# A change to a kernel

A Trainium2 kernel in raw Bass. Each change is traced through the code before it is run; then its result is given, and at the end why.

## The inputs

From the reference program:

~~~python
D_MODEL = 1024
BATCH = 1
SEQ = 512
DEPTH = 1
DEC_BATCH = 8
DEC_SEQ = 4
PAST_LEN = 1024
PAGE_SIZE = 128
D_MIX = D_MODEL
D_A = D_MIX // 4
G_A = 4
GD_A = D_A // G_A
CHUNK = 128
HEAD_DIM = 64
H_B = (D_MIX - D_A) // HEAD_DIM
D_B = H_B * HEAD_DIM
D_IN = 2 * D_A + 3 * D_B
DILATED = ((128, 1), (512, 4), (2048, 16))
WIN_MAX = max(w for w, _ in DILATED)
QBLK = 128
ROT_DIM = HEAD_DIM // 4
ROPE_THETA = 500000.0
PEER_HEADS = 8
N_KEYS = 128
N_EXPERTS = N_KEYS * N_KEYS
D_KEY = 256
DK_HALF = D_KEY // 2
TOPK = 16
TOK_BLK = 256
EPS = 1e-6
NEG = -1e30
kernel_name = "hybrid_gmlp_dilated_peer_step"
_drawn_inputs = setup_inputs
def setup_inputs(seed: int = 0) -> dict:
    key = jax.random.key(seed)
    ks = jax.random.split(key, 20)
    buf = min(WIN_MAX, PAST_LEN)
    f32 = jnp.float32
    nrm = lambda k, shape, sc: jax.random.normal(k, shape, f32) * sc
    return {
        "x_prompt": nrm(ks[0], (BATCH, SEQ, D_MODEL), 1.0),
        "x_sample": nrm(ks[1], (DEC_BATCH, DEC_SEQ, D_MODEL), 1.0),
        "cache_k_win": nrm(ks[2], (DEPTH, DEC_BATCH, buf, H_B, HEAD_DIM), 1.0),
        "cache_v_win": nrm(ks[3], (DEPTH, DEC_BATCH, buf, H_B, HEAD_DIM), 1.0),
        "attn_norm": 1.0 + nrm(ks[4], (DEPTH, D_MODEL), 0.02),
        "w_in": nrm(ks[5], (DEPTH, D_MODEL, D_IN), D_MODEL ** -0.5),
        "ln_v_g": 1.0 + nrm(ks[6], (DEPTH, D_A), 0.02),
        "ln_v_b": nrm(ks[7], (DEPTH, D_A), 0.02),
        "w_s": nrm(ks[8], (DEPTH, G_A, CHUNK, CHUNK), CHUNK ** -0.5),
        "b_s": 1.0 + nrm(ks[9], (DEPTH, G_A, CHUNK), 0.1),
        "w_out": nrm(ks[10], (DEPTH, D_MIX, D_MODEL), D_MIX ** -0.5),
        "ffn_norm": 1.0 + nrm(ks[11], (DEPTH, D_MODEL), 0.02),
        "peer_w_q": nrm(ks[12], (DEPTH, D_MODEL, PEER_HEADS * D_KEY), D_MODEL ** -0.5),
        "peer_sub_keys": nrm(ks[13], (DEPTH, PEER_HEADS, 2, N_KEYS, DK_HALF), DK_HALF ** -0.5),
        "peer_u": nrm(ks[14], (DEPTH, N_EXPERTS, D_MODEL), D_MODEL ** -0.5),
        "peer_v": nrm(ks[15], (DEPTH, N_EXPERTS, D_MODEL), 0.25),
        "final_norm": 1.0 + nrm(ks[16], (D_MODEL,), 0.02),
    }
def setup_inputs(seed=0):
    import zlib
    import numpy as np
    out = dict(_drawn_inputs(seed))
    spreads = {}
    factors = {'attn_norm': 2.829,
     'ln_v_g': 19.484,
     'ln_v_b': 20.205,
     'ffn_norm': 9.695,
     'final_norm': 23.367}
    for name, (base, spread) in spreads.items():
        noise = np.random.default_rng([zlib.crc32(name.encode()), seed]).standard_normal(out[name].shape)
        drawn = base * np.exp(spread * noise) if base else spread * noise
        out[name] = __import__('jax').numpy.asarray(drawn.astype(out[name].dtype))
    for name, factor in factors.items():
        out[name] = (out[name] * factor).astype(out[name].dtype)
    return out
~~~

## The kernel

This version passes the check below. Parts that the changes do not touch are left out, as marked.

~~~python
import math
from contextlib import ExitStack
import numpy as np
import concourse.bass as bass
from concourse import mybir
from concourse.alu_op_type import AluOpType as ALU
ACT = mybir.ActivationFunctionType
AX = mybir.AxisListType
F32 = mybir.dt.float32
U32 = mybir.dt.uint32
P = 128
D = 1024
KD = D // P
SEQ = 512
NB, NS = 8, 4
NSAMP = NB * NS
PAST = 1024
DA, DB, NH, HD = 256, 768, 12, 64
# ... lines 19 to 21 left out
TILES = [(t * P, P) for t in range(SEQ // P)] + [(SEQ, NSAMP)]
NT = len(TILES)
SAMP = NT - 1
HALF = DB // 2
CHUNKS = [("uv", 0, 2 * DA)] + [(n, 2 * DA + i * DB + j * HALF, HALF)
# ... lines 27 to 36 left out
CG, NCG = 32, 3
OUT_COLS = ((0, 192), (192, 384), (384, 512))
GROWS = SROWS // NCG
HEADS = 8
NKEYS = 128
# ... lines 42 to 48 stand in the diff
STEPS = [HEADS] * (NT - 1) + [HEADS // GROUPS]
FIRST = [sum(STEPS[:t]) for t in range(NT)]
NSTEP = sum(STEPS)
DOTS_FIRST, DOTS_PROJ = 12, 75
# ... lines 53 to 59 stand in the diff
          y_p, y_s, k_p, v_p, k_s, v_s, gv_s):
    ctx = ExitStack()
    with ctx:
        def sb(name, n, dt=F32):
            return ctx.enter_context(nc.sbuf_tensor(name, [P, n], dt))
        def sem(name):
            return ctx.enter_context(nc.semaphore(name))
# ... lines 67 to 70 left out
        area_v = sb("area_v", 6400)
        area_c = sb("area_c", 3328)
        def cut(area, a, *dims):
            n = math.prod(dims)
            v = area[:, a:a + n]
            if len(dims) == 2:
                v = v.rearrange("p (a b) -> p a b", a=dims[0])
            if len(dims) == 3:
                v = v.rearrange("p (a b c) -> p a b c", a=dims[0], b=dims[1])
            return v
# ... lines 81 to 99 left out
        v_ring = u_ring + [cut(area_r, s * D, D) for s in range(VR - UR)]
# ... lines 101 to 106 left out
        x_tile = [x_first] + [cut(area_x, t * D, D) for t in range(1, NT)]
# ... lines 108 to 122 left out
        OROWS = (NCG - 1) * CG + GROWS
# ... lines 124 to 132 left out
        lngb = cut(area_c, 1408, 2, DA)
        w_s = cut(area_c, 1920, GA * P)
        tril = cut(area_c, 2432, P)
        rope_ab = cut(area_c, 2560, 2 * 192)
        rope = cut(area_c, 2944, NT * 32)
        w_sb = cut(area_c, 3104, GA * NSAMP)
        w_s32 = cut(area_c, 3232, GA * NS)
# ... lines 140 to 147 stand in the diff
        den = cut(area_v, (NT + 1) * D, NSTEP)
        eid_samp = cut(area_c, 3072, SLOTS)
        gate_samp = cut(area_c, 3200, SLOTS)
        gain = sb("gain", D)
        gain_col = sb("gain_col", 2 * KD)
        ident = sb("ident", P)
        iota = sb("iota", TOPK)
        small = sb("small", 24)
        eps = sb("eps", 1)
        att = sb("att", 2 * SR * 4)
        s_left = sb("s_left", 2 * NKEYS)
        tops_all = sb("tops", SLOTS)
        tops = tops_all[:].rearrange("p (h k) -> p h k", h=HEADS)
# ... lines 161 to 168 stand in the diff
        hid = [hid_two[:, s * SLOTS:(s + 1) * SLOTS] for s in range(2)]
        val = [rt[:, c * TOPK:(c + 1) * TOPK] for c in range(2)]
# ... lines 171 to 181 left out
        bank = [ctx.enter_context(nc.psum_tensor(f"bank{i}", [P, 2, 512], F32)) for i in range(4)]
        def half(i):
            return bank[i // 2][:, i % 2, :]
        def wide(i, n):
            return bank[i].rearrange("p a b -> p (a b)")[:, 0:n]
        acc = bank[0]
# ... lines 188 to 197 left out
        k_out, v_out, y_out = sem("k_out"), sem("v_out"), sem("y_out")
# ... lines 199 to 207 left out
                                                              sem("summed_up"), sem("normed"))
        p_turned, pT_ready, pv_done, att_ready = sem("p_turned"), sem("pT_ready"), sem("pv_done"), sem("att_ready")
# ... lines 210 to 216 stand in the diff
        u_landed = [sem(f"u_landed{s}") for s in range(UR)]
        v_landed = [sem(f"v_landed{s}") for s in range(VR)]
        x_landed = [sem(f"x_landed{s}") for s in range(XR)]
        x_free, hid_ready, bent_ready, col_ready, diag_ready = (sem("x_free"), sem("hid_ready"), sem("bent_ready"),
                                                                sem("col_ready"), sem("diag_ready"))
# ... lines 222 to 233 stand in the diff
        NC = len(CHUNKS)
        UNITS = [(c, 0) for c in range(NC)] + [(c, t) for c in range(NC) for t in range(1, NT)]
# ... lines 236 to 259 left out
        ATT, GROUP = [], []
# ... lines 261 to 278 left out
        def span(u):
            return (P, (u[1] + 1) * P) if u[0] != "s" else (NCG * CG, SCOLS)
# ... lines 281 to 284 left out
        def score_psum(u, n):
# ... lines 286 to 292 stand in the diff
        BY_DVE = [h * TOPK + j for h in range(HEADS - JOBS_AHEAD) for j in (4, 5, 9, 10)]
# ... lines 294 to 328 left out
        def wait_apart(engine, what, value):
            engine.wait_ge(what, value)
            engine.sem_inc(passed, 1)
# ... lines 332 to 336 left out
        def _(sp):
            def load_x(t):
                a, n = TILES[t]
                src = x_p[a:a + n, :] if t < SAMP else x_s
                sp.dma_start(x_tile[t][0:n, :], src).then_inc(x_in[t], 16)
            def load_w(m):
                s = piece(m)
                _, a, n = CHUNKS[m % NC]
                sp.dma_start(cut(area_w, s * PIECE, KD * n), w_in[:, KD * a:KD * (a + n)]).then_inc(w_in_sem[s], 16)
            def load_w_o(i):
                sp.dma_start(w_o_half[i], w_out[:, i * KD // 2:(i + 1) * KD // 2, :]).then_inc(w_out_in[i], 16)
# ... lines 348 to 359 left out
            part = KD // 2 * CHUNKS[0][2]
# ... lines 361 to 458 left out
        def _(pe):
            pe.wait_ge(ident_in, 16)
            def turn(out, src, n):
                return pe.transpose(out, src, ident[0:n, 0:n])
# ... lines 463 to 465 left out
            def turn_h(t):
# ... lines 467 to 475 left out
                for k in range(KD):
                    mm = turn(bank[b][:, k // 4, (k % 4) * P:(k % 4) * P + n], src[0:n, k * P:(k + 1) * P], n)
                mm.then_inc(h_turned, 1)
            def turn_qk(i):
# ... lines 480 to 485 left out
                for j in range(3):
                    mm = turn(half(4 + i % 2)[:, j * P:j * P + n], src[0:n, j * P:(j + 1) * P], n)
                mm.then_inc(qk_turned, 1)
            def mix(t):
# ... lines 490 to 494 left out
                for g in range(GA):
                    lhs = w_s[:, g * P:(g + 1) * P] if t < SAMP else w_sb[0:n, g * NSAMP:(g + 1) * NSAMP]
                    mm = pe.matmul(half(6 + t % 2)[0:n, g * HD:(g + 1) * HD], lhs, vn[0:n, t, g * HD:(g + 1) * HD],
                                   start=True, stop=True)
                mm.then_inc(mixed_done, 1)
            def project(u):
# ... lines 501 to 516 left out
                for k in range(KD):
                    if u == 0 and k == KD // 2:
                        pe.wait_ge(w_in_sem[0], 16)
                    if grouped(t):
                        cols = DA if c == 0 else P
                        for g in range(w // cols):
                            mm = pe.matmul(out_half(u)[CG * g:CG * g + n, 0:cols], featT[:, k, a:a + n],
                                           w_now[:, k, g * cols:(g + 1) * cols], start=(k == 0), stop=(k == KD - 1))
                    else:
                        mm = pe.matmul(out_half(u)[0:n, 0:w], featT[:, k, a:a + n], w_now[:, k, 0:w],
                                       start=(k == 0), stop=(k == KD - 1))
                mm.then_inc(proj_done, 1)
            def turn_gated(t):
# ... lines 530 to 533 left out
                for k in range(2):
                    mm = turn(half(6 + t % 2)[:, k * P:k * P + n], u_tok[0:n, t, k * P:(k + 1) * P], n)
                mm.then_inc(g_turned, 1)
            def scores(u):
# ... lines 538 to 541 left out
                elif u >= 2:
                    pe.wait_ge(masked, u - 1)
                if not sample:
                    h, t = unit
                    r0, pr = HD * (h % 2), h // 2
                    n = (t + 1) * P
                    mm = pe.matmul(score_psum(u, n), qT[r0:r0 + HD, pr, t * P:(t + 1) * P], kT[r0:r0 + HD, pr, 0:n],
# ... lines 549 to 557 stand in the diff
                                        (CK, SCOLS, kT[:, :, SEQ:TOK])):
                        for i in range(2):
                            for g in range(NCG):
                                pr = 2 * g + i
                                mm = pe.matmul(wide(0, D)[CG * g:CG * g + CG, lo:hi],
                                               q_blk[b % 2][:, pr * CG:(pr + 1) * CG],
                                               src[:, pr, :], start=(i == 0), stop=(i == 1))
                mm.then_inc(scored, 1)
            def turn_probs(u):
# ... lines 567 to 573 left out
                for j, a in enumerate(range(0, n, P)):
                    w = min(P, n - a)
                    if ATT[u][0] != "s":
                        mm = turn(half(4 + u % 2)[0:w, j * r:(j + 1) * r], score_of(u)[0:r, a:a + w], r)
                    else:
                        rows = ident[0:r, 0:r].rearrange("p (g w) -> p g w", w=CG)[:, :, 0:GROWS]
                        out = half(4 + u % 2)[0:w, j * SROWS:(j + 1) * SROWS].rearrange("p (g w) -> p g w", w=GROWS)
                        mm = pe.matmul(out, score_of(u)[0:r, a:a + w], rows, start=True, stop=True)
                mm.then_inc(p_turned, 1)
            def outputs(us):
# ... lines 584 to 588 left out
                if unit[0] != "s":
                    t = unit[1]
                    for j in range(t + 1):
                        for u in us:
                            h = ATT[u][0]
                            r0 = HD * (h % 2)
                            mm = pe.matmul(half(6 + u % 2)[r0:r0 + HD, 0:P], v_tok[:, j, h * HD:(h + 1) * HD],
                                           prob_of(u)[:, j * P:(j + 1) * P], start=(j == 0), stop=(j == t))
                            if j == t and u == us[0]:
                                mm.then_inc(pv_done, 1)
                else:
                    b = unit[1]
                    pe.wait_ge(vc_in[b % 2], 16 * (1 + b % 2) * (b // 2 + 1))
                    for j in range(CK // P + 1):
# ... lines 603 to 610 left out
                        for g in range(NCG):
                            rows = CG if g < NCG - 1 else GROWS
                            a = j * SROWS + g * GROWS
                            mm = pe.matmul(out[CG * g:CG * g + rows, 0:DB // NCG], prob_of(u)[0:nk, a:a + rows],
                                           v[:, g * (DB // NCG):(g + 1) * (DB // NCG)], start=(j == 0), stop=new)
                mm.then_inc(pv_done, 1)
            def turn_outputs(u):
                pe.wait_ge(o_copied, ATT[u][1] + 1)
                for c in range(2):
                    mm = turn(half(6 + u % 2)[:, c * OROWS:(c + 1) * OROWS], o_stage[0:OROWS, c * P:(c + 1) * P], OROWS)
# ... lines 621 to 634 left out
            def turn_pair(g):
# ... lines 636 to 638 left out
                for j, u in enumerate(GROUP[g]):
                    turn(half(4 + g % 2)[:, j * P:(j + 1) * P], score_of(u)[:, 0:P], P).then_inc(p_turned, 1)
            def output_pair(g):
# ... lines 642 to 644 left out
                for j, u in enumerate(GROUP[g]):
                    h = ATT[u][0]
                    pe.matmul(half(6 + g % 2)[HD * j:HD * j + HD, 0:P], v_tok[:, 0, h * HD:(h + 1) * HD],
                              prob_of(u), start=True, stop=True).then_inc(pv_done, 1)
            def project_first(k):
# ... lines 650 to 654 left out
                for c in range(2):
                    mm = pe.matmul(half(2 + c), featT[:, k, 0:P], w_o_half[k // m][:, k % m, c * 512:(c + 1) * 512],
                                   start=(k == 0), stop=(k == KD - 1))
                    if k == KD - 1:
                        mm.then_inc(out_done, 1)
# ... lines 660 to 670 left out
            def project_out(t, c, tokens=0):
                a, n = TILES[t]
                v = 2 * t + c
                if v >= 2:
                    pe.wait_ge(x2_ready, v - 1)
                ps = half(4 + c)
                def w(k, lo, hi):
                    return w_o_cols[c][:, k, lo - c * 512:hi - c * 512]
                for k in range(KD):
                    if k == KD // 2:
                        weigh_first(tokens)
                    if t < SAMP:
                        mm = pe.matmul(ps[0:n, :], featT[:, k, a:a + n], w(k, c * 512, (c + 1) * 512),
                                       start=(k == 0), stop=False)
                    else:
                        for g, (lo, hi) in enumerate(OUT_COLS):
                            pe.matmul(ps[CG * g:CG * g + n, 0:hi - lo], featT[:, k, a:a + n],
                                      w(k, c * 512 + lo, c * 512 + hi), start=(k == 0), stop=False)
                pe.wait_ge(x_in[t], 32)
                for g, (lo, hi) in enumerate(OUT_COLS if t == SAMP else ((0, 512),)):
                    mm = pe.matmul(ps[CG * g:CG * g + n, 0:hi - lo], ident[0:n, 0:n],
                                   x_tile[t][0:n, c * 512 + lo:c * 512 + hi], start=False, stop=True)
                mm.then_inc(out_done, 1)
# ... lines 694 to 701 stand in the diff
                src = xn_tile[t] if t > 0 else x_tile[0]
                if t > 0:
                    pe.wait_ge(xn_ready, t + 1)
                for i in range(2):
# ... lines 706 to 710 left out
                    for k in range(4):
                        f = (i * 4 + k) * P
                        mm = turn(half(6 + i)[:, k * P:k * P + n], src[0:n, f:f + P], n)
                    mm.then_inc(xn_turned, 1)
            def queries(i, tokens=0):
                for c in range(2):
                    half_queries(i, c, tokens)
            def half_queries(i, c, tokens=0):
                h = JOBS[i][0]
                a, n = job_tokens(i)
                w = wq_first[h] if i < HEADS else wq_ring[(i - HEADS) % 3]
                if i < HEADS:
                    pe.wait_ge(wq_in[h], 16)
                else:
                    pe.wait_ge(wq_again[(i - HEADS) % 3], 16 * ((i - HEADS) // 3 + 1))
                if i >= 1:
                    pe.wait_ge(q_copied[c], i)
                for k in range(KD):
                    mm = pe.matmul(half(4 + c)[:, 0:n], w[:, k, c * P:(c + 1) * P], featT[:, k, a:a + n],
                                   start=(k == 0), stop=(k == KD - 1))
                    if k == KD - 1:
                        mm.then_inc(q_done[c], 1)
                    if k % 4 == 3:
                        weigh_first(tokens)
            def key_scores(i):
# ... lines 736 to 739 left out
                for t in ts:
# ... lines 741 to 744 left out
                    for c in range(2):
                        col = q_col_first[c] if i < HEADS else q_col_rest[c][:, a - first:a - first + n]
# ... lines 747 to 758 stand in the diff
                    pe.wait_ge(acc_read, t)
                for c in range(2):
# ... lines 761 to 773 stand in the diff
                pe.wait_ge(x_landed[s], 16 * (i // XR + 1))
                pe.wait_ge(diag_ready, by_pe(i) + 1)
                for c in range(2):
                    mm = pe.matmul(acc[0:n, c, :], diag[by_pe(i) % DG][:, 0:n], x_ring[s][:, D + c * 512:D + (c + 1) * 512],
                                   start=(i == 0), stop=False, skip_group_check=True)
                mm.then_inc(x_free, 1)
# ... lines 780 to 826 left out
            attend(NG0, NG)
# ... lines 828 to 852 stand in the diff
                else:
# ... lines 854 to 867 left out
        def _(act):
            def copy(out, src, scale=1.0):
                return nc.scalar.activation(out, src, ACT.Copy, scale=scale)
# ... lines 871 to 892 left out
            def copy_qkT(i):
# ... lines 894 to 899 left out
                copy(dst[:, b:b + 3, a:a + n], src).then_inc(qkT_ready, 1)
# ... lines 901 to 1019 left out
            def store_heads(u):
                h, t = ATT[u]
                r0 = HD * (h % 2)
                act.wait_ge(pv_done, u + 1)
                copy(featT[r0:r0 + HD, 2 + h // 2, t * P:(t + 1) * P],
                     half(6 + u % 2)[r0:r0 + HD, 0:P]).then_inc(att_ready, 1)
# ... lines 1026 to 1033 left out
            def copy_xnT(t):
                a, n = TILES[t]
                for i in range(2):
                    act.wait_ge(xn_turned, 2 * t + i + 1)
                    src = half(6 + i).rearrange("p (k n) -> p k n", k=4)[:, :, 0:n]
                    copy(featT[:, 4 * i:4 * i + 4, a:a + n], src).then_inc(xnT_ready, 1)
# ... lines 1040 to 1042 left out
            def copy_half_q(i, c):
# ... lines 1044 to 1048 left out
                copy(dst, half(4 + c)[:, 0:n]).then_inc(q_copied[c], 1)
            def copy_s(i):
                h, ts = JOBS[i]
                for t in ts:
# ... lines 1053 to 1055 left out
                    copy(s_of(t, h), half(6 + k % 2)[0:TILES[t][1], 0:2 * NKEYS], scale).then_inc(s_ready, 1)
# ... lines 1057 to 1070 left out
                nc.scalar.activation(tops[:, h, :], tops[:, h, :], ACT.Exp,
                                     accum_out=den[:, k - HEADS:k - HEADS + 1]).then_inc(head_exped, 1)
# ... lines 1073 to 1084 stand in the diff
                g = gate[:, j:j + 1] if t < SAMP else gate_grp[:, j:j + 1]
                act.wait_ge(hid_ready, i + 1)
                nc.scalar.activation(bent[:, j:j + 1], hid[t % 2][:, j:j + 1], ACT.Gelu).then_inc(bent_ready, 1)
# ... lines 1088 to 1092 left out
                copy(w_col[:, j:j + 1], g, bent[:, j:j + 1]).then_inc(col_ready, 1)
                if i in BY_DVE:
                    return
                if by_pe(i) >= DG:
                    act.wait_ge(x_free, by_pe(i) - DG + 1)
                act.wait_ge(col_ready, i + 1)
                copy(diag[by_pe(i) % DG][:, 0:TILES[t][1]], eye, w_col[:, j:j + 1]).then_inc(diag_ready, 1)
# ... lines 1100 to 1106 stand in the diff
                copy(x_tile[t][0:n, :], acc[0:n].rearrange("p a b -> p (a b)")).then_inc(acc_read, 1)
            def square_y(t):
# ... lines 1109 to 1137 left out
            act.wait_ge(xn_ready, 1)
# ... lines 1139 to 1150 left out
            for u in range(NC, len(UNITS) + 2):
# ... lines 1152 to 1155 left out
                        root_ln(t)
                for i in TURN_AT.get(u, ()):
# ... lines 1158 to 1187 stand in the diff
            read_sum(0)
            for g in range(GROUPS):
                ins = copy(eye_samp[CG * g:CG * (g + 1), :], ident[CG * g:CG * (g + 1), CG * g:CG * (g + 1)])
# ... lines 1191 to 1211 left out
        def _(dve):
# ... lines 1213 to 1227 left out
            def invert_first():
                dve.wait_ge(squared, 1)
                then(vec.reciprocal(rstd[:, 0:1], rms[:, 0:1]))
                vec.tensor_scalar(rstd_q, rstd[:, 0:1], HD ** -0.5, None, ALU.mult).then_inc(h_ready, 1)
            def set_x_first():
                dve.wait_ge(squared2, 1)
                scaled_norm(0, x_cur, x_tile[0]).then_inc(xn_ready, 1)
            def norm_h(t):
                n = TILES[t][1]
                dve.wait_ge(squared, t + 1)
                scaled_norm(t, h_stage[t][0:n, :], x_tile[t][0:n, :]).then_inc(h_ready, 1)
# ... lines 1239 to 1244 left out
            def ln_apply(t):
# ... lines 1246 to 1252 left out
                vec.tensor_tensor(v, v, lngb[0:n, 1, :], ALU.add).then_inc(vn_ready, 1)
            def rotate(i, u):
# ... lines 1255 to 1266 left out
                vec.tensor_tensor(xr[:, :, 0:16], ab[:, 0], ab[:, 1], ALU.add).then_inc(roped, 1)
            def rotate_three(c, u):
# ... lines 1269 to 1278 left out
                vec.tensor_tensor(xr[:, :, :, 0:16], by_cos, by_sin, ALU.add).then_inc(roped, 3)
            def gate_u(t):
# ... lines 1281 to 1283 left out
                out = half(6 + t % 2)[0:n, 0:DA]
                ps = out.rearrange("p (g d) -> p g d", g=GA)
                then(vec.tensor_tensor(ps, ps, bs[0:n, b0:b0 + GA].unsqueeze(2).to_broadcast([n, GA, HD]), ALU.add))
# ... lines 1287 to 1294 stand in the diff
                dve.wait_ge(scored, u + 1)
                if u >= SR:
                    dve.wait_ge(p_turned, u - SR + 1)
                def negated(out, scores, counts, least):
                    return vec.tensor_tensor_reduce(out=out, in0=scores, in1=counts, scale=-1.0, scalar=3e38,
                                                    op0=ALU.add, op1=ALU.min, accum_out=least)
# ... lines 1301 to 1307 left out
            def normalise(u):
# ... lines 1309 to 1315 left out
                vec.tensor_scalar(score_of(u)[0:r, 0:n], score_of(u)[0:r, 0:n], st[0:r, 3:4], None,
                                  ALU.mult).then_inc(normed, 1)
# ... lines 1318 to 1327 left out
            def norm_x2(t):
                n = TILES[t][1]
                dve.wait_ge(squared2, t + 1)
                scaled_norm(t, xn_tile[t][0:n, :], x_tile[t][0:n, :]).then_inc(xn_ready, 1)
            def add_x(t):
                n = TILES[t][1]
                for c in range(2):
                    dve.wait_ge(out_done, 2 * t + c + 1)
                    xh = x_tile[t][0:n, c * 512:(c + 1) * 512]
                    vec.tensor_tensor(xh, xh, half(2 + c)[0:n, :], ALU.add).then_inc(x2_ready, 1)
            def route(k):
# ... lines 1339 to 1404 left out
                vec.tensor_reduce(picks[0:n], hot[0:n], AX.X, ALU.add).then_inc(route_link, 1)
                yield
                linked(12)
                def number(dst):
                    return vec.scalar_tensor_tensor(out=dst, in0=pick[0][0:n, :], scalar=float(NKEYS), in1=pick[1][0:n, :],
                                                    op0=ALU.mult, op1=ALU.add)
                if t == 0:
                    e = top[0:n, :]
# ... lines 1413 to 1419 stand in the diff
                else:
                    number(eid_samp[0:n, h * TOPK:(h + 1) * TOPK]).then_inc(eid_samp_ready, 1)
            def to_groups(dst, src):
                m = SLOTS // GROUPS
                for g in range(GROUPS):
                    ins = vec.tensor_copy(dst[g * NSAMP:(g + 1) * NSAMP, 0:m], src[0:NSAMP, g * m:(g + 1) * m])
# ... lines 1426 to 1435 left out
            def finish_head(k):
# ... lines 1437 to 1440 left out
                    dve.wait_ge(col_ready, (k - 2 * HEADS + 1) * TOPK)
# ... lines 1442 to 1450 stand in the diff
                ins = to_groups(eid[:, a:a + NSAMP], eid_samp)
                then(ins)
                dve.sem_inc(eid_ready, STEPS[SAMP])
            def set_x(t):
                if t >= 1:
                    dve.wait_ge(u_free, UR + SLOTS)
                if t >= 2:
                    dve.wait_ge(hid_ready, X_END[t - 1])
                if t < SAMP:
                    ins = vec.tensor_copy(x_cur, xn_tile[t])
                else:
                    for g in range(GROUPS):
                        ins = vec.tensor_copy(x_cur[g * NSAMP:(g + 1) * NSAMP, :], xn_tile[t][0:NSAMP, :])
                then(ins)
            def routings(ks):
                for k in ks:
                    yield from route(k)
                    yield
            def go_on(links, n=HEADS * NT * LINKS):
                for _ in range(n):
                    if next(links, SLOTS) == SLOTS:
                        break
            made_dots = [0]
            def dots_to(end):
                while made_dots[0] < end:
# ... lines 1476 to 1479 left out
                    vec.tensor_tensor_reduce(out=u_ring[s], in0=u_ring[s], in1=x_cur, scale=1.0, scalar=0.0,
                                             op0=ALU.mult, op1=ALU.add,
                                             accum_out=hid[0][:, i:i + 1]).then_inc(u_free, 1)
            def dot(t, j):
# ... lines 1484 to 1487 left out
                vec.tensor_tensor_reduce(out=u, in0=u, in1=x_cur, scale=1.0, scalar=0.0, op0=ALU.mult, op1=ALU.add,
                                         accum_out=hid[t % 2][:, j:j + 1]).then_inc(hid_ready, 1)
            def add_rows(i):
                s, k, x = x_slot(i), BY_DVE.index(i), x_tile[1]
                dve.wait_ge(col_ready, i + 1)
                if k >= 1:
# ... lines 1494 to 1499 stand in the diff
            def finish_y(t):
                n = TILES[t][1]
                s, y = rstd[0:n, t:t + 1], x_tile[t][0:n, :]
# ... lines 1503 to 1505 left out
                vec.scalar_tensor_tensor(out=y, in0=sum_of(t), scalar=s, in1=gain[0:n, :],
                                         op0=ALU.mult, op1=ALU.mult).then_inc(y_ready, 1)
# ... lines 1508 to 1515 left out
            vec.tensor_tensor(w3, w3, tril.unsqueeze(1).to_broadcast([P, GA, P]), ALU.mult).then_inc(ws_ready, 1)
# ... lines 1517 to 1530 left out
            vec.tensor_tensor(
# ... lines 1532 to 1534 left out
                ALU.mult).then_inc(wsb_ready, 1)
            add_x(0)
            for i in range(2):
                dve.wait_ge(xn_turned, i + 1)
                scale_turned(half(6 + i), 4 * i, 1).then_inc(xnT_ready, 1)
            dve.wait_ge(gain_in, 32)
            set_x_first()
            dve.wait_ge(xn_ready, 1)
# ... lines 1543 to 1545 left out
            dve.sem_inc(u_free, UR)
            links = route(1)
# ... lines 1548 to 1551 left out
            for u in range(NC, len(UNITS)):
# ... lines 1553 to 1564 left out
                if u - NC in ROUTE_PROJ:
                    go_on(links)
                    links = route(ROUTE_PROJ[u - NC])
# ... lines 1568 to 1574 left out
            for s in range(2):
                vec.memset(q_blk[s], 0.0).then_inc(qz, 1)
            links = [iter(())]
            def experts_between(i, j):
# ... lines 1579 to 1582 left out
                if j == 1 and i - NG0 == TOPS_ATT:
                    go_on(links[0])
                    finish_gates(0)
                for _ in range(dots_in_group(i, j)):
                    dots_to(min(made_dots[0] + 1, SLOTS))
                    go_on(links[0], 1)
# ... lines 1589 to 1602 stand in the diff
                for h in range(STEPS[t]):
                    g = FIRST[t] + h
                    ks = ROUTE_STEP.get(g, [])
                    links = routings(ks)
# ... lines 1607 to 1625 left out
        def _(pool):
# ... lines 1627 to 1645 left out
            def gather(ring, s, table, where, landed):
                nc.gpsimd.indirect_dma_start(
                    out=ring[s], out_offset=None, in_=table,
                    in_offset=bass.IndirectOffsetOnAxis(ap=where, axis=0)).then_inc(landed[s], 16)
            single = uv_tab.rearrange("e (two d) -> (e two) d", two=2)
            def gather_u(i):
                if i % TOPK == 0:
# ... lines 1653 to 1673 stand in the diff
                    else:
                        pool.wait_ge(x_free, by_pe(i - XR) + 1)
                a = (t % 2) * SLOTS + j
# ... lines 1677 to 1683 stand in the diff
                    gather_both(t, j)
# ... lines 1685 to 1687 left out
def shape_tables():
    r = np.arange(P)
    ident = np.eye(P, dtype=np.float32)
# ... lines 1691 to 1749 left out
~~~

## The check

Each version is built for the chip and then run in the instruction-level simulator with its race detector on. The run must end, and the outputs must be finite and agree with the reference within bounds. A version can fail by a data race, a semaphore race, a deadlock, NaN or inf, wrong values, a read of memory that it has not written, or a refusal by the build. The simulator fills memory that was never written with NaN and refuses most reads of bytes that still belong to an earlier tile.

## Change 1, to the kernel above

~~~diff
--- before.py
+++ after.py
@@ -42,7 +42,7 @@
 TOPK = 16
 SLOTS = HEADS * TOPK
 UR, VR, XR = 6, 12, 6
-DG = 4
+DG, DG_FIRST = 4, 8
 RING = 3
 GROUPS = P // NSAMP
 LINKS = 12
@@ -53,7 +53,11 @@
 ROUTE_PROJ = {1: 2, 7: 3, 13: 4, 20: 5}
 ROUTE_ATT = {1: 6, 7: 7}
 ROUTE_STEP = {g: [g + 2] for g in range(8, 24)} | {g: [2 * g - 22, 2 * g - 21] for g in range(24, 31)}
-TOPS_ATT, EID_SAMPLE = 15, 5
+TOPS_ATT = 15
+ROW_PE = 4
+NORM_ROW = {20: 1, 36: 2, 51: 3, 58: 4}
+SET_ROW = 62
+ROUTE_ROW = {88: HEADS, 103: HEADS + 1}
 JOBS_AHEAD = 3
 def build(nc, x_p, x_s, k_cache, v_cache, gains, gain_cols, w_in, ln_gb, w_sT, b_sT, w_out, w_q, keysT, uv_tab,
           ident_c, logc_c, smask_c, snew_c, rope_c, iota_c, tril_c, blockm_c,
@@ -140,8 +144,9 @@
         blockm = cut(area_c, 3248, NSAMP)
         bs = cut(area_c, 3280, 2 * GA)
         lnst = cut(area_c, 3288, NT * 8)
-        wd = [cut(area_c, g * D, D) for g in range(3)] + [cut(area_v, (NT - 1) * D, D)]
-        diag = [cut(area_c, s * P, P) for s in range(DG)]
+        diag_first = [cut(area_c, s * P, P) for s in range(DG_FIRST)]
+        diag = diag_first[:DG]
+        sum_first = cut(area_c, 2 * D, D)
         eye_samp = cut(area_c, D, NSAMP)
         w_col = cut(area_c, D + P, SLOTS)
         bent = cut(area_c, D + 2 * P, SLOTS)
@@ -161,8 +166,7 @@
         rt = sb("rt", 8 * TOPK)
         rtu = sb("rtu", 5 * TOPK, U32)
         eid = sb("eid", 2 * SLOTS, U32)
-        eidx = sb("eidx", SLOTS)
-        eidT = sb("eidT", 2 * SLOTS, U32)
+        eid_v = sb("eid_v", SLOTS, U32)
         gate = sb("gate", SLOTS)
         gate_grp = sb("gate_grp", NSAMP)
         hid_two = sb("hid", 2 * SLOTS)
@@ -210,7 +214,7 @@
         o_copied, o_turned = sem("o_copied"), sem("o_turned")
         out_done, x2_ready, squared2, xn_ready = sem("out_done"), sem("x2_ready"), sem("squared2"), sem("xn_ready")
         xn_turned, xnT_ready = sem("xn_turned"), sem("xnT_ready")
-        qz, wz = sem("qz"), sem("wz")
+        qz = sem("qz")
         q_done, q_copied = [sem(f"q_done{c}") for c in range(2)], [sem(f"q_copied{c}") for c in range(2)]
         s_done, s_ready = sem("s_done"), sem("s_ready")
         tops_exped = sem("tops_exped")
@@ -222,12 +226,12 @@
         head_exped, head_gated, summed_den = sem("head_exped"), sem("head_gated"), sem("summed_den")
         eye_ready, numbered = sem("eye_ready"), sem("numbered")
         x_added, rest_added = sem("x_added"), sem("rest_added")
-        u_free, v_free = sem("u_free"), sem("v_free")
-        gelu_done, w_ready, w_turned, wd_ready = sem("gelu_done"), sem("w_ready"), sem("w_turned"), sem("wd_ready")
+        u_free = sem("u_free")
+        gelu_done, w_ready, row_diag = sem("gelu_done"), sem("w_ready"), sem("row_diag")
+        row_weighed, row_added, first_summed = sem("row_weighed"), sem("row_added"), sem("first_summed")
         passed = sem("passed")
         samp_gates = sem("samp_gates")
-        eid_ready, eidx_ready, eid_samp_ready = sem("eid_ready"), sem("eidx_ready"), sem("eid_samp_ready")
-        eid_turned, eidT_ready = sem("eid_turned"), sem("eidT_ready")
+        eid_ready, eid_v_ready, eid_samp_ready = sem("eid_ready"), sem("eid_v_ready"), sem("eid_samp_ready")
         route_link = sem("route_link")
         acc_read, y_squared, y_ready = sem("acc_read"), sem("y_squared"), sem("y_ready")
         block = ctx.enter_context(nc.Block())
@@ -286,7 +290,8 @@
             return half(u % 2)[:, 0:n] if ATT[u][0] != "s" else wide(0, n)
         U_OF = [SLOTS] * (NT - 1) + [SLOTS // GROUPS]
         U_END = [sum(U_OF[:t + 1]) for t in range(NT)]
-        V_OF = [n for _, n in TILES]
+        PE_ROWS = [j for j in range(SLOTS) if j % ROW_PE == ROW_PE - 1]
+        DVE_ROWS = [j for j in range(SLOTS) if j not in PE_ROWS]
         X_END = [U_END[t] - U_END[0] for t in range(NT)]
         def x_slot(i):
             return (i + 1) % XR
@@ -549,9 +554,6 @@
                                    start=True, stop=True)
                 else:
                     b = unit[1]
-                    if b == EID_SAMPLE:
-                        turn_eid()
-                        pe.wait_ge(eidT_ready, 1)
                     pe.wait_ge(qb_ready, b + 1)
                     pe.wait_ge(kc_in[b % 2], 16 * (b // 2 + 1))
                     for lo, hi, src in ((0, 512, kc[b % 2][:, :, 0:512]), (512, CK, kc[b % 2][:, :, 512:CK]),
@@ -694,8 +696,8 @@
                 weigh_first(tokens)
             made = [0]
             def weigh_first(n):
-                for j in range(made[0], made[0] + n):
-                    weigh(j)
+                for k in range(made[0], made[0] + n):
+                    weigh_row(k)
                 made[0] += n
             def turn_xn(t):
                 n = TILES[t][1]
@@ -747,12 +749,6 @@
                         ps = half(6 + k % 2)[0:n, c * NKEYS:(c + 1) * NKEYS]
                         mm = pe.matmul(ps, col, keys[:, (2 * h + c) * NKEYS:(2 * h + c + 1) * NKEYS], start=True, stop=True)
                     mm.then_inc(s_done, 1)
-            def turn_eid():
-                pe.wait_ge(eidx_ready, HEADS)
-                turn(half(0)[:, 0:P], eidx[:], P).then_inc(eid_turned, 1)
-            def turn_weights():
-                pe.wait_ge(w_ready, 1)
-                turn(half(7)[:, 0:P], hid[0], P).then_inc(w_turned, 1)
             def start_sum(t):
                 n = TILES[t][1]
                 if t >= 2:
@@ -761,13 +757,21 @@
                     mm = pe.matmul(acc[0:n, c, :], ident[0:n, 0:n], x_tile[t][0:n, c * 512:(c + 1) * 512],
                                    start=(t != 1), stop=False, skip_group_check=True)
                 return mm
-            def weigh(j):
-                s, c, g = j % VR, j // GROUPS, j % GROUPS
-                pe.wait_ge(v_landed[s], 16 * (j // VR + 1))
-                for e in range(2):
-                    mm = pe.matmul(acc[CG * g:CG * g + CG, e, :], wd[g][:, c * CG:c * CG + CG],
-                                   v_ring[s][:, e * 512:(e + 1) * 512], start=False, stop=False, skip_group_check=True)
-                mm.then_inc(v_free, 1)
+            def weigh_row(k):
+                j = PE_ROWS[k]
+                pe.wait_ge(v_landed[j % VR], 16 * (j // VR + 1))
+                pe.wait_ge(row_diag, k + 1)
+                for c in range(2):
+                    mm = pe.matmul(acc[:, c, :], diag_first[k % DG_FIRST], v_ring[j % VR][:, c * 512:(c + 1) * 512],
+                                   start=(k == 0), stop=False, skip_group_check=True)
+                mm.then_inc(row_weighed, 1)
+            def sum_first_tile():
+                pe.wait_ge(row_added, len(DVE_ROWS))
+                for part in (x_tile[0], sum_first):
+                    for c in range(2):
+                        mm = pe.matmul(acc[:, c, :], ident[:], part[:, c * 512:(c + 1) * 512],
+                                       start=False, stop=False, skip_group_check=True)
+                mm.then_inc(first_summed, 1)
             def add_slot(t, j):
                 i = X_END[t - 1] + j
                 s, n = x_slot(i), TILES[t][1]
@@ -828,25 +832,23 @@
             pe.wait_ge(att_ready, len(ATT))
             pe.wait_ge(w_out_again[0], 16)
             project_out(1, 0)
-            turn_weights()
-            start_sum(0)
-            pe.wait_ge(wd_ready, 1)
             pe.wait_ge(w_out_again[1], 16)
-            project_out(1, 1, 4)
+            project_out(1, 1, 1)
             for t in range(2, NT + 1):
                 if t < NT:
-                    project_out(t, 0, 4)
-                    project_out(t, 1, 4)
+                    project_out(t, 0, 1)
+                    project_out(t, 1, 1)
                 turn_xn(t - 1)
-                weigh_first(4)
+                weigh_first(1)
             pe.wait_ge(xnT_ready, 2 * NT)
             pe.wait_ge(x2_ready, 2 * NT)
-            queries(HEADS, 4)
+            queries(HEADS, 1)
             for i in range(HEADS + 1, HEADS + JOBS_AHEAD):
-                queries(i, 4)
+                queries(i, 1)
                 key_scores(i - 1)
             key_scores(HEADS + JOBS_AHEAD - 1)
-            weigh_first(V_OF[0] - made[0])
+            weigh_first(len(PE_ROWS) - made[0])
+            sum_first_tile()
             for t in range(1, NT):
                 if t > 1:
                     start_sum(t)
@@ -1073,12 +1075,14 @@
             def gelu():
                 act.wait_ge(u_free, UR + SLOTS)
                 nc.scalar.activation(hid[0], hid[0], ACT.Gelu).then_inc(gelu_done, 1)
-            def copy_weights():
-                act.wait_ge(w_turned, 1)
-                act.wait_ge(wz, GROUPS)
-                for g in range(GROUPS):
-                    ins = copy(wd[g][:, 0:D:CG + 1], half(7)[:, CG * g:CG * (g + 1)])
-                ins.then_inc(wd_ready, 1)
+            turned_rows = [0]
+            def diags_to(n):
+                for k in range(turned_rows[0], min(n, len(PE_ROWS))):
+                    j = PE_ROWS[k]
+                    if k >= DG_FIRST:
+                        act.wait_ge(row_weighed, k - DG_FIRST + 1)
+                    copy(diag_first[k % DG_FIRST], ident[:], hid[0][:, j:j + 1]).then_inc(row_diag, 1)
+                turned_rows[0] = max(turned_rows[0], min(n, len(PE_ROWS)))
             def weigh_slot(t, j):
                 i = X_END[t - 1] + j
                 eye = ident[:] if t < SAMP else eye_samp
@@ -1100,7 +1104,7 @@
             def read_sum(t):
                 n = TILES[t][1]
                 if t == 0:
-                    act.wait_ge(v_free, VR + V_OF[0])
+                    act.wait_ge(first_summed, 1)
                 else:
                     act.wait_ge(x_free, by_pe(X_END[t]))
                     act.wait_ge(rest_added, 1)
@@ -1158,30 +1162,29 @@
                     copy_qkT(i)
             for t in range(1, NT):
                 copy_gT(t)
-            def clear(g):
-                copy(wd[g].rearrange("p (a b) -> p a b", a=KD), ident[:].unsqueeze(1).to_broadcast([P, KD, P]), 0.0).then_inc(wz, 1)
             act.wait_ge(qz, 2)
             act.wait_ge(qkT_ready, len(QK))
             sample_queries(0)
             sample_queries(1)
             attend(NG0, NG)
             gelu()
-            act.wait_ge(pv_done, len(ATT))
-            act.wait_ge(v_out, 16 * (NT + 1))
             act.wait_ge(masked, len(ATT))
-            for g in range(GROUPS):
-                clear(g)
-            copy_weights()
+            act.wait_ge(w_ready, 1)
+            diags_to(DG_FIRST)
             for t in range(1, NT + 1):
                 if t < NT:
                     read_out(t)
                     square_x2(t)
+                    diags_to(DG_FIRST + 5 * t - 5)
                 if t >= 2:
                     copy_xnT(t - 1)
+                    diags_to(DG_FIRST + 5 * t - 4 if t < NT else DG_FIRST + 17)
             copy_q(HEADS)
+            diags_to(DG_FIRST + 21)
             for i in range(HEADS + 1, HEADS + JOBS_AHEAD):
                 copy_s(i - 1)
                 copy_q(i)
+                diags_to(len(PE_ROWS))
             copy_s(HEADS + JOBS_AHEAD - 1)
             exp_head(HEADS)
             exp_head(HEADS + 1)
@@ -1287,8 +1290,6 @@
                 u3 = u_tok[0:n, t, :]
                 vec.tensor_tensor(u3, u3, out, ALU.mult).then_inc(gated, 1)
             def mask_max(u):
-                if ATT[u] == ("s", EID_SAMPLE):
-                    copy_eidT()
                 unit = ATT[u]
                 r, n = span(unit)
                 st = att[:, 4 * (u % (2 * SR)):4 * (u % (2 * SR)) + 4]
@@ -1413,7 +1414,7 @@
                     number(e).then_inc(numbered, 1)
                     wait_apart(dve, numbered, h + 1)
                     vec.tensor_scalar(eid[0:n, h * TOPK:(h + 1) * TOPK], e, 2.0, None, ALU.mult).then_inc(eid_ready, 1)
-                    vec.tensor_scalar(eidx[0:n, h * TOPK:(h + 1) * TOPK], e, 2.0, 1.0, ALU.mult, ALU.add).then_inc(eidx_ready, 1)
+                    vec.tensor_scalar(eid_v[0:n, h * TOPK:(h + 1) * TOPK], e, 2.0, 1.0, ALU.mult, ALU.add).then_inc(eid_v_ready, 1)
                 elif t < SAMP:
                     a = (t % 2) * SLOTS + h * TOPK
                     number(eid[0:n, a:a + TOPK]).then_inc(eid_ready, 1)
@@ -1442,9 +1443,6 @@
                 vec.reciprocal(d, d).then_inc(summed_den, 1)
                 wait_apart(dve, summed_den, k - HEADS + 1)
                 vec.tensor_scalar(gate[:, h * TOPK:(h + 1) * TOPK], tops[:, h, :], d, None, ALU.mult).then_inc(head_gated, 1)
-            def copy_eidT():
-                dve.wait_ge(eid_turned, 1)
-                vec.tensor_copy(eidT[:, 0:SLOTS], half(0)[:, 0:P]).then_inc(eidT_ready, 1)
             def sample_indices():
                 dve.wait_ge(eid_samp_ready, HEADS)
                 a = (SAMP % 2) * SLOTS
@@ -1494,6 +1492,17 @@
                     wait_apart(dve, x_added, k)
                 vec.scalar_tensor_tensor(out=x, in0=x_ring[s][:, D:2 * D], scalar=w_col[:, i:i + 1], in1=x,
                                          op0=ALU.mult, op1=ALU.add).then_inc(x_added, 1)
+            def add_row(j):
+                k, w = DVE_ROWS.index(j), hid[0][:, j:j + 1]
+                dve.wait_ge(v_landed[j % VR], 16 * (j // VR + 1))
+                x = (x_tile[0], sum_first)[k % 2]
+                if k >= 2:
+                    wait_apart(dve, row_added, k - 1)
+                if k == 1:
+                    ins = vec.tensor_scalar(x, v_ring[j % VR], w, None, ALU.mult)
+                else:
+                    ins = vec.scalar_tensor_tensor(out=x, in0=v_ring[j % VR], scalar=w, in1=x, op0=ALU.mult, op1=ALU.add)
+                ins.then_inc(row_added, 1)
             def weights():
                 dve.wait_ge(gelu_done, 1)
                 vec.tensor_tensor(hid[0], hid[0], gate[:], ALU.mult).then_inc(w_ready, 1)
@@ -1589,14 +1598,22 @@
             attend(NG0, NG, experts_between)
             dots_to(SLOTS)
             dve.wait_ge(pv_done, len(ATT))
-            dve.sem_inc(v_free, VR)
             weights()
-            for t in range(1, NT):
-                norm_x2(t)
-            dve.wait_ge(xn_ready, 2)
-            set_x(1)
-            go_on(routings([HEADS, HEADS + 1]))
-            dve.wait_ge(w_turned, 1)
+            dve.wait_ge(w_ready, 1)
+            links = iter(())
+            for j in range(SLOTS):
+                if j in NORM_ROW:
+                    norm_x2(NORM_ROW[j])
+                if j == SET_ROW:
+                    dve.wait_ge(xn_ready, 2)
+                    set_x(1)
+                if j in ROUTE_ROW:
+                    go_on(links)
+                    links = route(ROUTE_ROW[j])
+                if j in DVE_ROWS:
+                    add_row(j)
+                    go_on(links, 1)
+            go_on(links)
             finish_head(HEADS)
             finish_head(HEADS + 1)
             for t in range(1, NT):
@@ -1653,21 +1670,28 @@
                     pool.wait_ge(eid_ready, i // TOPK + 1)
                 pool.wait_ge(u_free, i + 1)
                 gather(u_ring, i % UR, single, eid[:, i:i + 1], u_landed)
+            def wait_row(j):
+                if j in PE_ROWS:
+                    pool.wait_ge(row_weighed, PE_ROWS.index(j) + 1)
+                else:
+                    pool.wait_ge(row_added, DVE_ROWS.index(j) + 1)
             def gather_v(j):
-                if j == 0:
-                    pool.wait_ge(eidT_ready, 1)
+                if j % TOPK == 0:
+                    pool.wait_ge(eid_v_ready, j // TOPK + 1)
                 if j < UR:
                     pool.wait_ge(u_free, UR + max(i for i in range(SLOTS) if i % UR == j) + 1)
-                else:
-                    pool.wait_ge(v_free, j + 1)
-                tok = (j % GROUPS) * NSAMP + j // GROUPS
-                gather(v_ring, j % VR, single, eidT[:, tok:tok + 1], v_landed)
+                elif j < VR:
+                    pool.wait_ge(pv_done, len(ATT))
+                else:
+                    wait_row(j - VR)
+                gather(v_ring, j % VR, single, eid_v[:, j:j + 1], v_landed)
             def gather_both(t, j):
                 i = X_END[t - 1] + j
                 if j % TOPK == 0:
                     pool.wait_ge(eid_ready, U_END[t - 1] // TOPK + j // TOPK + 1)
                 if i < XR:
-                    pool.wait_ge(v_free, V_OF[0] + 2 * i + 2)
+                    for k in range(2):
+                        wait_row(SLOTS - VR + 2 * i + k)
                 else:
                     if i - XR in BY_DVE:
                         pool.wait_ge(x_added, BY_DVE.index(i - XR) + 1)
@@ -1677,7 +1701,7 @@
                 gather(x_ring, x_slot(i), uv_tab, eid[:, a:a + 1], x_landed)
             for i in range(U_END[0]):
                 gather_u(i)
-            for j in range(V_OF[0]):
+            for j in range(SLOTS):
                 gather_v(j)
             for t in range(1, NT):
                 for j in range(U_OF[t]):
~~~

### Trace

1. The diff, hunk by hunk.
 - Constants: `DG_FIRST` 8, `ROW_PE` 4, `NORM_ROW`, `SET_ROW`, `ROUTE_ROW`; `EID_SAMPLE` goes.
 - `area_c`: `wd` becomes `diag_first` (words 0..1024, `diag` its first four) and `sum_first` (2048..3072).
 - `eidx`, `eidT` become `eid_v`.
 - Semaphores: `wz`, `v_free`, `eidT_ready` and others go; `row_diag`, `row_weighed`, `row_added`, `first_summed`, `eid_v_ready` come.
 - `PE_ROWS` holds 3, 7, ..., 127 (32 rows); `DVE_ROWS` holds the other 96.
 - PE: `weigh_row`, `sum_first_tile`; the `weigh_first` calls that took 4 now take one row.
 - ACT: `diags_to` replaces `clear` and `copy_weights`; the waits on `pv_done` and `v_out` go.
 - DVE: `add_row`, with norms, `set_x(1)` and two routings between rows.
 - Pool: `wait_row`, and `gather_v` by slot index.

2. Do the new buffers hit live data? `sum_first` ends at 3072 and `eid_samp` starts there; `eye_samp`, `w_col` and `bent` fill 1024..1408. `sum_first` covers the tail of `w_s`, `tril`, `rope_ab` and most of `rope`. Its first write is DVE row k=1, after `dve.wait_ge(pv_done, len(ATT))`, and PE's `mix` precedes that in PE order. The range equals the old `wd[2]`. Closed by that wait.

3. `add_row`: k=0 adds into `x_tile[0]`, k=1 writes `sum_first` outright, and k>=2 waits `row_added >= k-1`, which covers row k-2 of the same buffer. k=95 waits 94. No read before a write. The scalar `hid[0][:, j:j+1]` is covered by `dve.wait_ge(w_ready, 1)`.

4. Sum: `weigh_row(0)` has `start=True` on both banks of `acc`; later rows and `sum_first_tile` have `start=False`, and the latter waits `row_added` 96. `read_sum(0)` waits `first_summed`. The residual enters through `x_tile[0]`. Arithmetic holds.

5. Does the x ring reuse v slots safely? i=0 waits rows 116, 117 (v slots 8, 9), the pair the old `v_free` count named; i=5 waits 126, 127. Each slot's last row is named, so this closes.

6. PE row counts. `project_out` calls `weigh_first(tokens)` at `k == KD // 2` and again after `out_done`. `project_out(1, 1, 1)` gives k=0, 1. Each t in 2..4 gives four, plus one after each of four `turn_xn`: 2 + 12 + 4 = 18. `half_queries` weighs at k=3 and k=7, so `queries(8, 1)` takes 18..21, `queries(9, 1)` 22..25, `queries(10, 1)` 26..29, and the tail 30, 31. The total is 32, as `PE_ROWS`.

7. Diagonals: `diags_to(8)` comes before `read_out(1)`. After `copy_q(8)` ACT goes to 29; k=28 waits `row_weighed >= 21`, and the second half's `q_done` comes after k=20. For t=4, `diags_to(23)`: k=22 waits 15, and k=14 precedes `out_done` of (4, 1). These close, and they confirm the count in step 6.

8. Norms: at j=20 DVE waits `squared2` 2, which needs `out_done` of tile 1, hence only row 3. At j=58 it waits `squared2` 5, hence k=14, row 59; gather 59 waits row 47, and gather 58 waits row 46, already added. No cycle here.

9. Routing: can `route(8)` get its scores when it starts at j=88? DVE runs `add_row(88)`, then `go_on(links, 1)`, the first link. The scores of job 8 come from `key_scores(8)`, then `copy_s(8)` and `s_ready`. PE's order is `queries(i, 1)` then `key_scores(i - 1)` with i=9, so `key_scores(8)` stands behind k=25. That row is `PE_ROWS[25]` = 103, weighed at the last k of `half_queries(9, 1)`.

10. Row 103 needs its gather. Pool issues in order and each wait blocks the following gathers. `gather_v(j)` calls `wait_row(j - 12)`: 100 needs row 88, 101 needs row 89, 102 needs row 90, 103 needs row 91. Rows 88, 89 and 90 belong to DVE. So `key_scores(8)` cannot start until DVE has added rows 89 and 90.

11. DVE reaches row 89 only after one link of `route(8)`, and row 91 after three. The body of `route` up to its last link is left out, so the exact place of its score wait is unseen. Does it need scores within the first three links? It picks the top 16 of each 128-key score row, and the last operations, `picks` and `number`, combine what that selection gave. An opening that touches no score for three links is implausible. If the first link waits for `s_ready`, DVE stops after row 88, Pool stops at gather 101, PE stops at row 103's `v_landed`, and ACT stops in `copy_s(8)`. Each waits on the one before it, and DVE on ACT.

12. Could ACT or another path supply the scores earlier? `copy_s(HEADS)` is the first statement in ACT's loop at i=9, and it needs `s_done` from that same `key_scores(8)`. `copy_s` for tile 0 concerns heads of another job. The old code ran these routings while PE weighed rows independently of DVE, so the cycle did not exist. The second start has the same shape: `route(9)` begins at row 103 with its first link after row 104 or so (103 is a PE row), while `key_scores(9)` stands behind k=29, row 119, whose gather queue needs rows 105 and 106 from DVE.

13. The removed `act.wait_ge(v_out, 16 * (NT + 1))` also ordered `norm_x2`, through `squared2`, behind the value stores. If `xn_tile` overlays `v_tok`, that would be an open write against a DMA read. The definition of `xn_tile` and any other wait on `v_out` are left out, so it stays a possibility only.

14. Operands: `diag_first` and `v_ring` are SBUF matmul operands, `eid_v` is U32 written as `eid` is, and ACT's `Copy` with a `[P, 1]` scale matches `weigh_slot`. Space shrinks.

15. Weighing: the routing cycle holds on every schedule, given that `route` reads scores in its first three links. The `v_out` race depends on unseen layout. The forecast is that the run stops with DVE just past row 88 and PE before row 103.

Verdict before the run: it deadlocks (chance of passing: 14 in 100).

### Result

The version deadlocked.

~~~text
DeadlockException: Deadlock detected!
simulate(): machine quiescent with 9 timeline(s) still parked — deadlock:
  Core 0: DVE waits for ACT, ACT waits for PE, PE waits for PL, PL waits for DVE.
  Core 0: DVE is stuck at I-9697 (EventSemaphore, just before kernel.py:1349): s_ready (Sem182) is 8 and must be >= 9. ACT I-5038 (Activation, kernel.py:872) would add 1, but ACT is stuck at it; 31 more instructions would add to it.
  Core 0: ACT is stuck at I-5038 (Activation, kernel.py:872): s_done (Sem181) is 8 and must be >= 9. PE I-2336 (Matmult, kernel.py:750) would add 1, but comes 5 instructions after I-2329, where PE is stuck; 31 more instructions would add to it.
  Core 0: PE is stuck at I-2329 (EventSemaphore, just before kernel.py:765): v_landed7 (Sem197) is 128 and must be >= 144. PL I-13488 (DMACopy, kernel.py:1664) would add 16, but comes 5 instructions after I-13479, where PL is stuck; 2 more instructions would add to it.
  Core 0: PL is stuck at I-13479 (RegisterMove, just before kernel.py:1664): row_added (Sem225) is 67 and must be >= 68. DVE I-9703 (TensorScalarPtr, kernel.py:1504) would add 1, but comes 4 instructions after I-9697, where DVE is stuck; 28 more instructions would add to it.
  Core 0: SP is stuck at I-191 (DMACopy, kernel.py:354): q_done1 (Sem178) is 10 and must be >= 11. PE I-2377 (Matmult, ker
~~~

## Trying a fix

Steps 9 to 12 found it: DVE parks on `s_ready` 9 after row 88; ACT on `s_done` 9; PE on row 103's `v_landed7` 144; Pool, before gather 101, on `row_added` 68, row 89. The SP line is cut. Both `ROUTE_ROW` starts need moving.

~~~diff
--- before.py
+++ after.py
@@ -58,5 +58,5 @@
 NORM_ROW = {20: 1, 36: 2, 51: 3, 58: 4}
 SET_ROW = 62
-ROUTE_ROW = {88: HEADS, 103: HEADS + 1}
+ROUTE_ROW = {92: HEADS, 107: HEADS + 1}
 JOBS_AHEAD = 3
 def build(nc, x_p, x_s, k_cache, v_cache, gains, gain_cols, w_in, ln_gb, w_sT, b_sT, w_out, w_q, keysT, uv_tab,
~~~

The first link now follows row 92, after rows 89 and 90 that release gathers up to 103. Routing 9 starts after row 108, past rows 105 and 106 that gather 119 needs. Twelve links fit from 92 to 106, and twelve from 108 to 122. Left-out waits in `copy_s`, or a race from the removed `v_out` wait that the deadlock hid, remain the risk; a pass is still likelier. Chance of passing: 77 in 100.

The patched version passed the check.

The run confirms that later starts for both routings end the deadlock, and it ran on to the end with no race reported; the patched version was not run on a chip. It tests neither start alone. The patch cures the fault by moving each routing's links three DVE rows later; with twelve links each, they still all run between rows. That each routing has twelve links rests partly on left-out lines of `route`.

## Why change 1 failed

The rule comes from code and message: a wait may not depend on work queued behind it. Before the change, the refills waited on `v_free`, which DVE raised once by `VR` and PE then raised row by row, so a DVE blocked in one of these two routings held back no gather into the v ring. A chip would hang too: the Trainium skill's page on debugging hangs lists an unsatisfiable set of semaphore waits as a cause.

The trace in hindsight. The forecast was right, by the true cause. Steps 9 to 11 decided it.

Step 11 asks whether scores are needed "within the first three links", and step 15 repeats "in its first three links". The bound is two: row 90 is added before the third link, so a wait there would find gathers 101 and 102 released.

Step 11 guessed at the hidden body of `route`; the message settles it, since DVE blocks in the first link. The second cycle of step 12 was not reached; by count the patched version removes it, since its second routing first runs a link after row 108. Step 13's doubt over `v_out` rested on left-out lines; the patched version keeps that removal, and its run reported no race.

To carry over. When ring refills come to depend on an engine that also waits for another engine's results, find the last ring row queued ahead of the producer of that result, and check that, before it can block, the waiting engine has released every refill that waits on it in the in-order gather queue, up to and including that row's.
